# A change to a kernel

A Trainium2 kernel in raw Bass. Each change is traced through the code before it is run; then its result is given, and at the end why.

## The inputs

From the reference program:

~~~python
D_MODEL = 1024
BATCH = 1
SEQ = 128
DEPTH = 2
DEC_BATCH = 1
DEC_SEQ = 256
PAST_LEN = 128
GRID_W = 64
HEAD_DIM = 64
ROPE_BASE = 10000.0
QBLOCK = 128
A_HEADS = 8
A_KV_HEADS = 2
WINDOW = 128
B_HEADS = 8
B_DK = 64
B_DV = 64
RET_CHUNK = 128
C_HEADS = 16
NB_ROWS = 8
NB_COLS = 16
D_FF = 2816
N_EXPERTS = 8
TOP_K = 2
D_FF_EXPERT = 2816
N_EVEN = (DEPTH + 1) // 2
N_ODD = DEPTH // 2
EPS = 1e-6
NEG = -1e30
A_Q = A_HEADS * HEAD_DIM
A_KV = A_KV_HEADS * HEAD_DIM
B_QK = B_HEADS * B_DK
B_V = B_HEADS * B_DV
IN_EVEN = A_Q + 2 * A_KV + 2 * B_QK + 2 * B_V
MIX_EVEN = A_Q + B_V
C_W = C_HEADS * HEAD_DIM
kernel_name = 'hybrid_diffusion_prefix_step'
_drawn_inputs = setup_inputs
def setup_inputs(seed: int = 0) -> dict:
    key = jax.random.key(seed)
    ks = jax.random.split(key, 32)
    def nrm(i, shape, scale):
        return jax.random.normal(ks[i], shape, jnp.float32) * scale
    D = D_MODEL
    base = jnp.asarray(np.log(2.0 ** (5 + np.arange(B_HEADS)) - 1.0), jnp.float32)
    return {
        'x_prompt': nrm(0, (BATCH, SEQ, D), 1.0),
        'x_sample': nrm(1, (DEC_BATCH, DEC_SEQ, D), 1.0),
        'cache_a_k': nrm(2, (DEC_BATCH, N_EVEN, PAST_LEN, A_KV_HEADS, HEAD_DIM), 1.0),
        'cache_a_v': nrm(3, (DEC_BATCH, N_EVEN, PAST_LEN, A_KV_HEADS, HEAD_DIM), 1.0),
        'state_ret_fwd': nrm(4, (DEC_BATCH, N_EVEN, B_HEADS, B_DK, B_DV), 1.0),
        'state_ret_bwd': nrm(5, (DEC_BATCH, N_EVEN, B_HEADS, B_DK, B_DV), 1.0),
        'cache_c_k': nrm(6, (DEC_BATCH, N_ODD, PAST_LEN, C_HEADS, HEAD_DIM), 1.0),
        'cache_c_v': nrm(7, (DEC_BATCH, N_ODD, PAST_LEN, C_HEADS, HEAD_DIM), 1.0),
        'c': nrm(8, (DEC_BATCH, D), 1.0),
        'c_ctx': nrm(9, (D,), 1.0),
        'mod_w': nrm(10, (DEPTH, D, 6 * D), D ** -0.5),
        'mod_b': nrm(11, (DEPTH, 6 * D), 0.02),
        'norm1_g': 1.0 + nrm(12, (DEPTH, D), 0.02),
        'norm2_g': 1.0 + nrm(13, (DEPTH, D), 0.02),
        'final_g': 1.0 + nrm(14, (D,), 0.02),
        'ev_w_in': nrm(15, (N_EVEN, D, IN_EVEN), D ** -0.5),
        'ev_w_out': nrm(16, (N_EVEN, MIX_EVEN, D), MIX_EVEN ** -0.5),
        'ev_sink': nrm(17, (N_EVEN, A_HEADS), 0.5),
        'ev_ret_logit_fwd': base + nrm(18, (N_EVEN, B_HEADS), 0.1),
        'ev_ret_logit_bwd': base + nrm(19, (N_EVEN, B_HEADS), 0.1),
        'ev_ffn_w_gu': nrm(20, (N_EVEN, D, 2 * D_FF), D ** -0.5),
        'ev_ffn_w_down': nrm(21, (N_EVEN, D_FF, D), D_FF ** -0.5),
        'od_w_qkv': nrm(22, (N_ODD, D, 3 * C_W), D ** -0.5),
        'od_w_out': nrm(23, (N_ODD, C_W, D), C_W ** -0.5),
        'od_rpb': nrm(24, (N_ODD, C_HEADS, 2 * NB_ROWS - 1, 2 * NB_COLS - 1), 0.1),
        'od_w_router': nrm(25, (N_ODD, D, N_EXPERTS), D ** -0.5),
        'od_moe_w_gu': nrm(26, (N_ODD, N_EXPERTS, D, 2 * D_FF_EXPERT), D ** -0.5),
        'od_moe_w_down': nrm(27, (N_ODD, N_EXPERTS, D_FF_EXPERT, D), D_FF_EXPERT ** -0.5),
    }
def setup_inputs(seed=0):
    import zlib
    import numpy as np
    out = dict(_drawn_inputs(seed))
    spreads = {}
    factors = {'final_g': 7.888, 'ev_sink': 8.0, 'od_rpb': 3.055}
    for name, (base, spread) in spreads.items():
        noise = np.random.default_rng([zlib.crc32(name.encode()), seed]).standard_normal(out[name].shape)
        drawn = base * np.exp(spread * noise) if base else spread * noise
        out[name] = jnp.asarray(drawn.astype(out[name].dtype))
    for name, factor in factors.items():
        out[name] = (out[name] * factor).astype(out[name].dtype)
    return out
~~~

## The kernel

This version passes the check below. Parts that the changes do not touch are left out, as marked.

~~~python
from contextlib import ExitStack
import numpy as np
import concourse.bass as bass
from concourse import mybir
F32 = mybir.dt.float32
F32R = mybir.dt.float32r
I32 = mybir.dt.int32
U32 = mybir.dt.uint32
ALU = mybir.AluOpType
ACT = mybir.ActivationFunctionType
AX = mybir.AxisListType.X
P = 128
D = 1024
KD = D // P
T = 3
# ... lines 16 to 31 left out
HL = 3
BLK = 1024
SB = 4
FS = 512
# ... lines 36 to 44 left out
EB = GB + DB
# ... lines 46 to 48 left out
MOD_EARLY, MOD_PER = 2, 2
IN_BLOCKS = IN_EVEN * KD // BLK
B_OUT0 = B_MOD1 + MOD_CH * SB + IN_BLOCKS
N_MOD1, N_IN = [B_MOD1 + b for b in range(MOD_EARLY * SB)], []
while len(N_MOD1) + len(N_IN) < MOD_CH * SB + IN_BLOCKS:
    N_IN.append(B_MOD1 + len(N_MOD1) + len(N_IN))
    for _ in range(min(MOD_PER, MOD_CH * SB - len(N_MOD1))):
        N_MOD1.append(B_MOD1 + len(N_MOD1) + len(N_IN))
assert len(N_IN) == IN_BLOCKS and SB % MOD_PER == 0
B_FFN = B_OUT0 + 2 * SB
B_QKV = B_FFN + EB
B_OUT1 = B_QKV + 6 * SB
B_MOE = B_OUT1 + 2 * SB
assert IN_EVEN % 512 == 256 and EB % RAW == 0 and EB % HL == 0 and (MOD_STEP * SB) % RAW == 0
# ... lines 63 to 66 left out
for _name, _n in (("ident", P), ("ones", P), ("before", P), ("slots", T * P), ("experts", E), ("sel", 4 * P),
                  ("ropec", 2 * DH), ("ropes", 2 * DH), ("mask0", 2 * 3 * P), ("ahead", P), ("behind", P),
# ... lines 69 to 72 left out
def constants():
# ... lines 74 to 78 left out
    put("ident", np.eye(P))
# ... lines 80 to 84 left out
    for m, rows in enumerate(((0, 2, 4), (1, 3, 4), (0, 2, 4, 5), (1, 3, 4, 5))):
# ... lines 86 to 100 left out
    put("ahead", np.maximum(d, 0))
# ... lines 102 to 112 left out
def build(nc, a, outs):
# ... lines 114 to 119 left out
    with ExitStack() as ctx:
# ... lines 121 to 123 left out
        def sb(name, shape, dt=F32, at=None):
            n = 4 * int(np.prod(shape[1:]))
            n = (n + 31) // 32 * 32
            o = top[0] if at is None else at
            h = nc.alloc_sbuf_tensor_at(name, shape, dt, offset=o)
            if at is None:
# ... lines 130 to 136 left out
        whi = sb("whi", [P, HL, BLK], F32R)
        wlo = sb("wlo", [P, HL, BLK], F32R)
# ... lines 139 to 155 left out
        sg = sb("sg", [P, T, FS])
        ohT_more = sb("ohT_more", [P, T - 1, T * P], F32R, at=sg_at)
# ... lines 158 to 177 left out
        mst = sb("mst", [4, MOD_STEP, 512], at=mst_at)
# ... lines 179 to 221 left out
        rot = sb("rot", [P, 2, 640], at=kd_at)
        dm2 = sb("dm2", [P, B_HEADS, P], at=kd_at + 8 * 1024)
        gn = sb("gn", [P, T, B_W], at=kd_at)
        gn2 = sb("gn2", [P, T, B_W], at=kd_at + 4 * T * B_W)
        tmp_w = sb("tmp_w", [P, T, D], at=region)
# ... lines 227 to 234 left out
        ps = ctx.enter_context(nc.psum_tensor("ps", [P, 8, 512], F32))
# ... lines 236 to 239 left out
        ident = cst("ident")
# ... lines 241 to 244 left out
        pe_used = sem("pe_used")
# ... lines 246 to 271 left out
        gate_ev = sem("gate_ev")
# ... lines 273 to 323 left out
        gu_v = sem("gu_v")
        ft_ps = sem("ft_ps")
        ft_hi = sem("ft_hi")
        ft_lo = sem("ft_lo")
# ... lines 328 to 344 left out
        sc_v = sem("sc_v")
        stored = sem("stored")
        stored_sp = sem("stored_sp")
        def slot_h(b):
            return (b if b < B_MOE else b - B_MOE) % HL
        def slot_r(b):
            return (b if b < B_MOE else b - B_MOE) % RAW
        def conv_hi(act, b, n=None, loads=None):
            s, r = slot_r(b), slot_h(b)
            act.wait_ge(w_loaded[s], 16 * (b // RAW + 1) if loads is None else loads)
            act.wait_ge(pe_used, (b if n is None else n) + 1)
            nc.scalar.activation(whi[:, r, :], rawb[:, s, :], ACT.Copy).then_inc(hi_done, 1)
        def conv_lo(dve, b, n=None, loads=None):
            s, r = slot_r(b), slot_h(b)
            dve.wait_ge(hi_done, (b if n is None else n) + 1)
            nc.vector.tensor_tensor(wlo[:, r, :], rawb[:, s, :], whi[:, r, :].bitcast(F32),
                                    ALU.subtract).then_inc(lo_done, 1)
        class Ahead:
            def __init__(self, eng, conv, start):
                self.eng, self.conv, self.b = eng, conv, start
            def to(self, end):
                while self.b < end:
                    self.conv(self.eng, self.b)
                    self.b += 1
# ... lines 369 to 385 left out
        def chunks(numbers, ncols):
            out, at = [], 0
            for o in range(0, ncols, 512):
                n = min(512, ncols - o)
                k = KD * n // BLK
                out.append((numbers[at:at + k], o, n))
                at += k
            return out
        IN_CH = chunks(N_IN, IN_EVEN)
        QKV_CH = chunks(range(B_QKV, B_OUT1), 3 * C_W)
        OUT_CH = [chunks(range(B_OUT0, B_FFN), D), chunks(range(B_OUT1, B_MOE), D)]
        def mod_behind(b):
            return [i for i, m in enumerate(N_MOD1) if b < m <= b + MOD_PER and b + 1 in N_MOD1] if b in N_IN else []
        def mod_bank(c):
            return 4 + c if c < MOD_EARLY else 6 + c % 2
        def mod_buf(c):
            return mst[:, c, :] if c < MOD_EARLY else mst1[:, :]
        BEFORE = [sum(b % RAW == s for b in range(B_MOE)) for s in range(RAW)]
        def y_of(buf, i=0):
            end = DB * T * P - i * D
            return buf[:, :, :].rearrange("p a n -> p (a n)")[:, end - D:end]
        def turned(i):
            return ohT[:, :] if i == 0 else ohT_more[:, i - 1, :]
        G_END = {ph[2] + ph[3]: ph[0] for ph in FF_PH if ph[1] == 0}
# ... lines 410 to 415 stand in the diff
        OH_TURN = {GB + 5 + 2 * t: t for t in range(T)}
        ONE_HOT = GB + 10
        GATHER = {GB + 12: 0, GB + 14: 1}
        def down_bank(nt, t):
            return 2 * t if nt == T else 4 * (t + T - 1 - nt) if nt > 1 else 4
        def sc_inc(nt, i):
            return 1 if i < 6 * nt - 1 else 6 * (T - nt) + 1
        def ga_inc(nt, half):
            return 1 + 2 * (T - nt) if half == 0 else 1
        def y_at(nt, e, t):
            return e * T + (T + 1 - nt) + (t + 1)
        GM_DONE = [0, T * len(IN_CH)]
        block = ctx.enter_context(nc.Block())
        @block.sync
        def _(sp):
            def load(b, src, n=None):
                sp.wait_ge(lo_done, (b if n is None else n) + 1)
                view = rawb[:, slot_r(b), :]
                if len(src.shape) == 3:
                    view = view.rearrange("p (k n) -> p k n", n=src.shape[2])
                sp.dma_start(view, src).then_inc(w_loaded[slot_r(b)], 16)
            def load_mod1(b):
                c, i = b // SB, b % SB
                load(N_MOD1[b], kn(mod_w[1])[:, 2 * i:2 * i + 2, 512 * c:512 * (c + 1)])
            def load_chunks(ch, w):
                for bs, o, n in ch:
                    rows = BLK // n
                    for i, b in enumerate(bs):
                        load(b, kn(w)[:, i * rows:(i + 1) * rows, o:o + n])
                        for m in mod_behind(b):
                            load_mod1(m)
            def load_ff(b0, gu, down, n0=None):
                guv = kn(gu)
                for s, g, j, k, o, n in FF_PH:
                    rows = BLK // n
                    for i in range(k):
                        load(b0 + j + i, guv[:, i * rows:(i + 1) * rows, g * FF + o:g * FF + o + n],
                             None if n0 is None else n0 + (j + i))
                for j in range(DB):
                    load(b0 + GB + j, down[j * P:(j + 1) * P, :], None if n0 is None else n0 + (GB + j))
# ... lines 456 to 467 left out
            load_chunks(OUT_CH[0], w_out0[0])
            load_ff(B_FFN, w_gu[0], w_down[0])
            load_chunks(QKV_CH, w_qkv[0])
            load_chunks(OUT_CH[1], w_out1[0])
            sp.wait_ge(lo_done, B_MOE + RAW)
            with sp.Fori(0, E) as e:
                load_ff(B_MOE, moe_gu[0, bass.ds(e, 1)].rearrange("e d n -> (e d) n"),
                        moe_down[0, bass.ds(e, 1)].rearrange("e d n -> (e d) n"), n0=e * EB + B_MOE)
        @block.gpsimd
        def _(pool):
# ... lines 478 to 493 left out
            for d, src in enumerate((lg_f, lg_b)):
# ... lines 495 to 499 left out
            for d, src in enumerate((st_f, st_b)):
# ... lines 501 to 547 left out
            for d, dst in enumerate((new_f, new_b)):
# ... lines 549 to 597 left out
        def _(pe):
            def rows_bc(b, q, m, half):
                for part in (mr_hi, mr_lo):
                    mm = nc.tensor.matmul(ps[:, b, :], sel_r[q:q + 6, m * P:(m + 1) * P],
                                          part[q:q + 6, 512 * half:512 * (half + 1)], start=(part is mr_hi),
                                          stop=(part is mr_lo))
# ... lines 604 to 620 left out
            def turn_in(n, src, ready):
                for t in range(T):
# ... lines 623 to 625 left out
                    for kh in range(2):
                        for k in range(4):
                            mm = nc.tensor.transpose(ps[:, (2 * t) % 4 + kh, k * P:(k + 1) * P],
                                                     src(t, 4 * kh + k), ident)
                        mm.then_inc(tin_ps, 1)
            def norm(n, turn):
                norm_bc(n)
                turn_in(turn, lambda t, k: h[:, t, k * P:(k + 1) * P], lambda t: pe.wait_ge(h_rows, T * n + t + 1))
                norm_gate(n)
                pe.wait_ge(tin_lo, 6 * (turn + 1))
            def mod1(b):
                c, i = b // SB, b % SB
                pe.wait_ge(lo_done, N_MOD1[b] + 1 + RAW)
                if i == 0 and c >= MOD_EARLY + 2:
                    pe.wait_ge(mod_ev, MOD_STEP + MOD_CH + c - 1)
                elif i == 0 and c >= MOD_EARLY:
                    pe.wait_ge(gate_ev, 1)
                for kk in range(2):
                    k = 2 * i + kk
                    nc.tensor.matmul(ps[:, mod_bank(c), :], cs4[:, 4 * k:4 * k + P], wblk(whi, N_MOD1[b], 512)[:, kk, :],
                                     start=(k == 0), stop=False)
                    mm = nc.tensor.matmul(ps[:, mod_bank(c), :], cs4[:, 4 * k:4 * k + P],
                                          wblk(wlo, N_MOD1[b], 512)[:, kk, :], start=False, stop=(k == KD - 1))
                mm.then_inc(pe_used, 1)
            def dense(ch, base, gates=None):
                for c, (bs, o, n) in enumerate(ch):
                    if c == 1 and gates is not None:
                        pe.wait_ge(gate_ev, gates)
                    rows = BLK // n
                    for i, b in enumerate(bs):
                        pe.wait_ge(lo_done, b + 1 + RAW)
                        for kk in range(rows):
                            k = i * rows + kk
                            for t in range(T):
                                idx = T * c + t
                                if k == 0 and idx >= 6 and base is not None:
                                    pe.wait_ge(gm_ev, base + idx - 5)
                                mm = mm3(ps[:, idx % 6, 0:n], hT_hi[:, k, t * P:(t + 1) * P],
                                         hT_lo[:, k, t * P:(t + 1) * P], wblk(whi, b, n)[:, kk, :],
                                         wblk(wlo, b, n)[:, kk, :], k == 0, k == KD - 1)
                        mm.then_inc(pe_used, 1)
                        for m in mod_behind(b):
                            mod1(m)
            def attention(lay):
                npair, u0, p0, m0 = (4, 0, 0, 0) if lay == 0 else (8, 24, 4, 12)
                proj = proj0 if lay == 0 else proj1
                def prep(i):
                    if lay == 1 or i % 2 == 0:
# ... lines 674 to 676 left out
                        for c in range(4):
# ... lines 678 to 683 left out
                            mm = nc.tensor.transpose(ps[:, 4, c * P:(c + 1) * P], src, ident)
# ... lines 685 to 687 left out
                    for t in range(T):
                        mm = nc.tensor.transpose(ps[:, 5, t * P:(t + 1) * P], proj[:, t, P * i:P * (i + 1)], ident)
# ... lines 690 to 692 left out
                def scores(n):
# ... lines 694 to 701 left out
                    r = slice(DH * u, DH * (u + 1))
# ... lines 703 to 705 left out
                def turn_p(n):
# ... lines 707 to 711 left out
                    for c in range(nk):
                        mm = nc.tensor.transpose(ps[:, 2 + g % 2, c * P:(c + 1) * P],
                                                 s_p[:, g % 2, c * P:(c + 1) * P], ident)
                    mm.then_inc(at_pt, 1)
                def values(n):
# ... lines 717 to 730 left out
                    for c, v in enumerate(vs):
# ... lines 732 to 746 left out
            def retention():
                pe.wait_ge(at_done, 12)
                pe.wait_ge(kd_v, 4)
                for z, t in enumerate((0, 1, 0, 2)):
# ... lines 751 to 756 left out
                def turn(i):
                    if i:
                        pe.wait_ge(r_q, 2 * i)
                        pe.wait_ge(r_qd, i)
                    for o, bank in ((O_QR, 0), (O_KR, 1)):
                        for t in range(T):
                            mm = nc.tensor.transpose(ps[:, bank, t * P:(t + 1) * P],
                                                     proj0[:, t, o + P * i:o + P * (i + 1)], ident)
                    mm.then_inc(r_tr, 1)
                def att(j):
                    i, u = j // 2, j % 2
                    r = slice(DH * u, DH * (u + 1))
# ... lines 769 to 776 left out
                def out(j):
                    i, u = j // 2, j % 2
                    r = slice(DH * u, DH * (u + 1))
# ... lines 780 to 785 left out
                                              proj0[:, t, O_VR + DH * j:O_VR + DH * (j + 1)], start=True, stop=(t == 0))
                        if t:
                            sf, sb_ = (S0, SS) if t == 1 else (SS, S0)
                            c = (t - 1) * P
                            if t == 1 and j:
                                pe.wait_ge(r_o, j)
                            nc.tensor.matmul(o, rqd[r, i % 2, 0, c:c + P], sf[r, 0, i, :], start=False, stop=False)
                            mm = nc.tensor.matmul(o, rqd[r, i % 2, 1, c:c + P], sb_[r, 1, i, :], start=False, stop=True)
                    mm.then_inc(r_o, 1)
                pe.wait_ge(up_ev, 2)
                pe.wait_ge(ss_v, 2)
                turn(0)
                for j in range(9):
                    if j < 8:
                        att(j)
                        if j % 2 == 1 and j < 7:
                            turn(j // 2 + 1)
                    if j >= 1:
                        out(j - 1)
            def feed(nt, b0, n0, u, between=None):
                def at(v):
                    return v if u is None else u * (T * NS) + v
                def inc(t):
                    return 1 if t < nt - 1 else T - nt + 1
# ... lines 810 to 830 stand in the diff
                        pe.wait_ge(gate_ev, 2)
                    for i in range(nb):
                        begin(j + i)
                        for kk in range(rows):
                            k = i * rows + kk
                            for t in range(nt):
                                if k == 0 and s:
                                    pe.wait_ge(gu_v if g else sg_a, at(T * (s - 1) + t + 1))
                                mm = mm3(ps[:, nt * g + t, 0:n], hT_hi[:, k, t * P:(t + 1) * P],
                                         hT_lo[:, k, t * P:(t + 1) * P], wblk(whi, b0 + j + i, n)[:, kk, :],
                                         wblk(wlo, b0 + j + i, n)[:, kk, :], k == 0, k == KD - 1)
                        mm.then_inc(pe_used, 1)
                for j in range(DB):
                    begin(GB + j)
                    w_hi, w_lo = (wblk(w, b0 + GB + j, 512) for w in (whi, wlo))
                    for t in range(nt):
                        if j == 0:
                            pe.wait_ge(sg_a, at(T * NS))
                            if nt == T and t:
                                pe.wait_ge(gu_v, at(T * (NS - 1) + 2 * t - 1))
                        if j % 4 == 0:
                            pe.wait_ge(ft_lo, at(T * (j // 4) + t + 1))
                        for half in range(2):
# ... lines 854 to 856 left out
                    mm.then_inc(pe_used, 1)
# ... lines 858 to 864 left out
            def scatter(i, m, half):
                o = ps[:, 6 + half, :]
                yc = slice(512 * half, 512 * (half + 1))
                nc.tensor.matmul(o, turned(i)[:, m * P:(m + 1) * P], y_of(fT_hi, i)[:, yc], start=True, stop=False)
                return nc.tensor.matmul(o, turned(i)[:, m * P:(m + 1) * P], y_of(fT_lo, i)[:, yc], start=False, stop=True)
            def scatter_last(nt, e, i, within=True):
                if i == 0:
                    pe.wait_ge(y_lo, y_at(nt, e, -1))
                if i == 3 and within:
                    pe.wait_ge(ft_lo, (e + 1) * (T * NS) + T)
                pe.wait_ge(sc_v, e * 18 + max(i - 1, 0))
                scatter(0, i // 2, i % 2).then_inc(sc_ps, sc_inc(nt, i))
            def expert(nt, e):
                if nt > 1:
                    pe.wait_ge(sc_v, e * 18)
# ... lines 880 to 883 left out
                def between(b):
# ... lines 885 to 887 left out
                    if t < nt:
                        pe.wait_ge(ft_lo, (e + 1) * (T * NS) + T * NS)
                        if t > 1:
                            pe.wait_ge(oht_ev, e * T + (t - 1))
                        for m in range(T):
                            mm = nc.tensor.transpose(ps[:, 6 + t % 2, m * P:(m + 1) * P], oh[:, m, t * P:(t + 1) * P], ident)
# ... lines 894 to 898 left out
                feed(nt, B_MOE, e * EB + B_MOE, e + 1, between)
                for t in range(nt - 1):
                    pe.wait_ge(y_lo, y_at(nt, e, t))
                    for m in range(T):
                        for half in range(2):
# ... lines 904 to 906 left out
                            else:
                                pe.wait_ge(sc_v, e * 18 + (i - 1))
# ... lines 909 to 911 left out
            nc.tensor.transpose(ps[:, 6, 0:16], crow[:, :], ident[0:16, 0:16]).then_inc(cc_t, 1)
            pe.wait_ge(cs_lo, 1)
            with pe.Fori(0, MOD_CH // MOD_STEP) as it:
                for c in range(MOD_STEP):
                    for i in range(SB):
# ... lines 917 to 926 left out
                        mm.then_inc(pe_used, 1)
# ... lines 928 to 931 left out
            dense(IN_CH, 0, 1)
# ... lines 933 to 942 left out
            dense(OUT_CH[0], None)
# ... lines 944 to 946 left out
            dense(QKV_CH, GM_DONE[1], 3)
# ... lines 948 to 952 left out
            dense(OUT_CH[1], None)
# ... lines 954 to 961 left out
            pe.wait_ge(gate_ev, 4)
            for t in range(T):
                for m in range(t + 1):
                    mm = nc.tensor.matmul(ps[:, 3 + t, 0:E], cst("before") if m == t else cst("ones"), msk[:, m, :],
                                          start=(m == 0), stop=(m == t))
# ... lines 967 to 986 left out
        def _(act):
# ... lines 988 to 1010 left out
            def norm(n, turn):
                norm_stats(n)
                turn_in(turn)
                act.wait_ge(gate_ps, n + 1)
                nc.scalar.activation(gate[:, :, :], ps[:, 4:8, :].rearrange("p (a b) n -> p a (b n)", a=2), ACT.Copy)\
                    .then_inc(gate_ev, 1)
            def mod1(b):
                ahead.to(N_MOD1[b] + 1 + HL)
                c = b // SB
                if b % SB == SB - 1:
                    act.wait_ge(pe_used, N_MOD1[b] + 1 + HL)
                    act.wait_ge(mod_out, 16 * (MOD_CH // MOD_STEP + (c if c >= MOD_EARLY else 0)))
                    nc.scalar.activation(mod_buf(c), ps[0:4, mod_bank(c), :], ACT.Copy).then_inc(mod_ev, 1)
            def dense(ch, base, proj, extra=None):
                for c, (bs, o, n) in enumerate(ch):
                    for b in bs:
                        ahead.to(min(b + HL + (b != ch[-1][0][-1]), B_MOE))
                        if b == bs[-1] and proj is not None:
                            for t in range(T):
                                idx = T * c + t
                                act.wait_ge(pe_used, b + 1 + HL)
                                nc.scalar.activation(proj[:, t, o:o + n], ps[:, idx % 6, 0:n], ACT.Copy).then_inc(gm_ev, 1)
                        ahead.to(min(b + 1 + HL, B_MOE))
                        for m in mod_behind(b):
                            mod1(m)
                    if extra is not None:
                        extra(c)
            def tables(c):
# ... lines 1039 to 1044 left out
                if 1 <= c <= 2:
                    for hd in range(4 * (c - 1), 4 * c):
                        nc.scalar.activation(dm[:, hd, :], cst("ahead"), ACT.Exp, scale=logd[:, 1, hd:hd + 1])
# ... lines 1048 to 1089 left out
                        exps(n)
                        if lay == 0 and n % 2 == 1:
                            m = n // 2
                            act.wait_ge(at_zs, m + 1)
                            nc.scalar.activation(a_es[:, m % 3, :], a_es[:, m % 3, :], ACT.Exp).then_inc(at_es, 1)
                    if n % 6 == 3 and n // 6 + 1 < npair:
                        prep(n // 6 + 1)
            def retention():
                act.wait_ge(u_ps, 3)
                for d, z in ((0, 0), (1, 2)):
                    nc.scalar.activation(up[:, d, :, :], ps[:, z, 0:4 * DH].rearrange("p (a b) -> p a b", b=DH), ACT.Copy)\
                        .then_inc(up_ev, 1)
                for i in range(4):
                    act.wait_ge(r_tr, i + 1)
                    nc.scalar.activation(rqT[:, i % 2, :], ps[:, 0, 0:T * P], ACT.Copy).then_inc(r_q, 1)
                    nc.scalar.activation(rkT[:, i % 2, :], ps[:, 1, 0:T * P], ACT.Copy, scale=SCALE).then_inc(r_q, 1)
                for t in range(T):
                    nc.scalar.activation(proj0[:, t, O_GR:], proj0[:, t, O_GR:], ACT.Silu).then_inc(gn_a, 1)
                act.wait_ge(gn_v, 1)
                nc.scalar.activation(gst[:, 2, :, :], gst[:, 1, :, :], ACT.Sqrt).then_inc(gn_a, 1)
            def feed(nt, b0, n0, u, conv, between=None):
                def at(v):
                    return v if u is None else u * (T * NS) + v
# ... lines 1113 to 1129 stand in the diff
                        act.wait_ge(pe_used, b0 + b + HL if n0 is None else n0 + (b + HL))
                        for t in range(nt):
                            nc.scalar.activation(sg[:, t, 0:n], ps[:, t, 0:n], ACT.Silu).then_inc(sg_a, inc(t))
                    if between is not None:
                        between(b)
            def loop_conv(e):
                done = [HL]
                def to(end, next_too=False):
                    while done[0] < (end if next_too else min(end, EB)):
                        j = done[0]
                        conv_hi(act, B_MOE + j, e * EB + (B_MOE + j),
                                (e * (EB // RAW) + (BEFORE[j % RAW] + j // RAW + 1)) * 16)
                        done[0] += 1
                return to
            def gathered(t, half, n, inc):
                act.wait_ge(ga_ps, n)
                nc.scalar.activation(hT_hi[:, 4 * half:4 * half + 4, t * P:(t + 1) * P],
                                     ps[:, 6 + half, :].rearrange("p (k n) -> p k n", n=P), ACT.Copy).then_inc(ga_hi, inc)
            def take_y(nt, e, t):
                own = t >= 0
                act.wait_ge(pe_used, e * EB + (B_MOE + HL + (EB if own else 0)))
                b = down_bank(nt, t) if own else 4
                nc.scalar.activation(y_of(fT_hi, nt - 1 - t if own else 0),
                                     ps[:, b:b + 2, :].rearrange("p a n -> p (a n)"), ACT.Copy)\
                    .then_inc(y_hi, 1 if own else T + 1 - nt)
            def expert(nt, e):
# ... lines 1156 to 1158 left out
                def between(b):
# ... lines 1160 to 1169 left out
                feed(nt, B_MOE, e * EB + B_MOE, e + 1, conv, between)
                for t in range(nt - 1):
                    take_y(nt, e, t)
                with act.If(e < E - 1):
                    conv(EB + HL, next_too=True)
# ... lines 1175 to 1179 left out
            with act.Fori(0, MOD_CH // MOD_STEP) as it:
# ... lines 1181 to 1183 left out
                for c in range(MOD_STEP):
                    while j < min((c + 1) * SB + HL, MOD_STEP * SB):
                        conv(j)
                        j += 1
                    act.wait_ge(pe_used, it * (MOD_STEP * SB) + ((c + 1) * SB + HL))
# ... lines 1189 to 1191 left out
            ahead = Ahead(act, conv_hi, B_MOD1)
# ... lines 1193 to 1196 left out
            dense(IN_CH, 0, proj0, tables)
# ... lines 1198 to 1203 left out
            dense(OUT_CH[0], None, None)
            norm(1, 2)
            feed(T, B_FFN, None, None, lambda end: ahead.to(min(B_FFN + end, B_MOE)))
            split_rows(2)
            ahead.to(B_QKV + HL)
            norm(2, 3)
            dense(QKV_CH, GM_DONE[1], proj1)
# ... lines 1211 to 1213 left out
            dense(OUT_CH[1], None, None)
# ... lines 1215 to 1219 left out
            act.wait_ge(pe_used, B_MOE + HL)
            for j in range(HL):
                conv_hi(act, B_MOE + j, None, (BEFORE[j] + 1) * 16)
# ... lines 1223 to 1238 left out
        def _(dve):
# ... lines 1240 to 1251 left out
                chain(nc.vector.reciprocal(st[:, 9:12], st[:, 6:9]))
                if n == 4:
                    dve.wait_ge(g_in, 16 * (n + 1))
                for t in range(T):
                    kind = min(t, 1)
                    if n < 4:
                        dve.wait_ge(bc_ps, 2 * n + kind + 1)
                    by = gbc[:, :] if n == 4 else ps[:, 4 * kind:4 * kind + 2, :].rearrange("p a n -> p (a n)")
                    ins = nc.vector.scalar_tensor_tensor(out=h[:, t, :], in0=x[:, t, :], scalar=st[:, 9 + t:10 + t],
                                                         in1=by, op0=ALU.mult, op1=ALU.mult)
                    if n == 4:
                        ins.then_inc(h_rows, 1)
                        continue
                    chain(ins)
                    nc.vector.tensor_tensor(h[:, t, :], h[:, t, :], ps[:, 4 * kind + 2:4 * kind + 4, :]
                                            .rearrange("p a n -> p (a n)"), ALU.add).then_inc(h_rows, 1)
            def turn_in(n):
                for t in range(T):
                    for kh in range(2):
                        dve.wait_ge(tin_hi, 6 * n + 2 * t + kh + 1)
                        sl = (slice(None), slice(4 * kh, 4 * kh + 4), slice(t * P, (t + 1) * P))
                        nc.vector.tensor_tensor(hT_lo[sl], ps[:, (2 * t) % 4 + kh, :].rearrange("p (k n) -> p k n", n=P),
                                                hT_hi[sl].bitcast(F32), ALU.subtract).then_inc(tin_lo, 1)
# ... lines 1275 to 1293 stand in the diff
            def tables(c):
                if c == 0:
                    dve.wait_ge(lg_in, 96)
                    dve.wait_ge(more_in, 16)
                    nc.vector.scalar_tensor_tensor(out=lgt[:, :, :], in0=lg[:, :, :], scalar=-1.0, in1=lg[:, :, :],
                                                   op0=ALU.mult, op1=ALU.max).then_inc(tb_v, 1)
                    chain(nc.vector.tensor_scalar(logd[:, :, :], lg[:, :, :], 0.0, None, ALU.min))
                if c == 1:
                    dve.wait_ge(tb_a, 1)
                    chain(nc.vector.tensor_tensor(logd[:, :, :], logd[:, :, :], lgt[:, :, :], ALU.subtract))
                    for d in range(2):
                        ins = nc.vector.tensor_scalar(kdec[:, d, :], logd[:, 1 + d, :], cst("kcol")[:, d:d + 1], None,
                                                      ALU.mult)
                    ins.then_inc(tb_v, 1)
                if c in (2, 3):
                    rotary(c - 1)
                if c == 3:
                    double_keys()
                if c != 4:
                    return
                dve.wait_ge(tb_a, 2)
                def over_heads(name):
                    return cst(name).unsqueeze(1).to_broadcast([P, B_HEADS, P])
                chain(nc.vector.tensor_tensor(dm[:, :, :], dm[:, :, :], over_heads("is_ahead"), ALU.mult))
# ... lines 1318 to 1336 left out
            def double_keys():
                dve.wait_ge(kv_in, 48)
                for c, src in enumerate((ck0[:, :], proj0[:, 1, O_KA:O_VA], proj0[:, 2, O_KA:O_VA], proj0[:, 0, O_KA:O_VA])):
# ... lines 1340 to 1393 left out
            def retention():
                for z, (d, t) in enumerate(((0, 0), (0, 1), (1, 0), (1, 2))):
# ... lines 1396 to 1422 left out
                dve.wait_ge(r_o, 8)
                def heads(ap):
                    return ap.rearrange("p (n d) -> p n d", d=DH)
                for t in range(T):
                    chain(nc.vector.tensor_reduce(gst[:, 0, t, :], heads(ps[:, 5 + t, :]), AX, ALU.add))
                chain(nc.vector.tensor_scalar(gst[:, 0, :, :], gst[:, 0, :, :], 1.0 / DH, None, ALU.mult))
                for t in range(T):
                    mean = gst[:, 0, t, :].unsqueeze(2).to_broadcast([P, 8, DH])
                    chain(nc.vector.tensor_tensor(heads(gn[:, t, :]), heads(ps[:, 5 + t, :]), mean, ALU.subtract))
                chain(nc.vector.tensor_tensor(gn2[:, :, :], gn[:, :, :], gn[:, :, :], ALU.mult))
                for t in range(T):
                    chain(nc.vector.tensor_reduce(gst[:, 1, t, :], heads(gn2[:, t, :]), AX, ALU.add))
                nc.vector.tensor_scalar(gst[:, 1, :, :], gst[:, 1, :, :], 1.0 / DH, EPS, ALU.mult, ALU.add).then_inc(gn_v, 1)
                dve.wait_ge(gn_a, 4)
                chain(nc.vector.reciprocal(gst[:, 3, :, :], gst[:, 2, :, :]))
                for t in range(T):
                    rs = gst[:, 3, t, :].unsqueeze(2).to_broadcast([P, 8, DH])
                    chain(nc.vector.tensor_tensor(heads(gn[:, t, :]), heads(gn[:, t, :]), rs, ALU.mult))
                    nc.vector.tensor_tensor(proj0[:, t, O_QR:O_KR], gn[:, t, :], proj0[:, t, O_GR:], ALU.mult)\
                        .then_inc(mix_done, 1)
            def feed(nt, n0, u, conv, between=None):
                def at(v):
                    return v if u is None else u * (T * NS) + v
# ... lines 1446 to 1453 stand in the diff
                                                .rearrange("p (c m) -> p c m", m=P), fT_hi[sl].bitcast(F32),
                                                ALU.subtract).then_inc(ft_lo, inc(t))
                def times_up(b):
                    s, n = U_END[b], WIDTH[U_END[b]]
                    dve.wait_ge(pe_used, n0 + (b + HL))
                    for t in range(nt):
                        dve.wait_ge(sg_a, at(T * s + t + 1))
# ... lines 1461 to 1472 stand in the diff
                    if between is not None:
                        between(b)
            def loop_conv(e):
                done = [HL]
                def to(end, next_too=False):
                    while done[0] < (end if next_too else min(end, EB)):
                        conv_lo(dve, B_MOE + done[0], e * EB + (B_MOE + done[0]))
                        done[0] += 1
                return to
            def one_hot(e):
                for m in range(T):
                    ins = nc.vector.tensor_scalar(oh[:, m, :], cst("slots"), posm[:, m, bass.ds(e, 1)], None, ALU.is_equal)
                ins.then_inc(oh_v, 1)
            def gathered(t, half, n, inc):
                dve.wait_ge(ga_hi, n)
                sl = (slice(None), slice(4 * half, 4 * half + 4), slice(t * P, (t + 1) * P))
                nc.vector.tensor_tensor(hT_lo[sl], ps[:, 6 + half, :].rearrange("p (k n) -> p k n", n=P),
                                        hT_hi[sl].bitcast(F32), ALU.subtract).then_inc(ga_lo, inc)
            def scattered(nt, e, i, m, half, col):
                dve.wait_ge(sc_ps, e * 18 + (i + 1))
                cols = slice(512 * half, 512 * (half + 1))
                nc.vector.scalar_tensor_tensor(out=acc[:, m, cols], in0=ps[:, 6 + half, :],
                                               scalar=comb[:, m, bass.ds(col, 1)], in1=acc[:, m, cols],
                                               op0=ALU.mult, op1=ALU.add).then_inc(sc_v, sc_inc(nt, i))
# ... lines 1497 to 1502 left out
            def expert(nt, e):
# ... lines 1504 to 1506 left out
                def between(b):
# ... lines 1508 to 1518 left out
                feed(nt, e * EB + B_MOE, e + 1, conv, between)
# ... lines 1520 to 1524 left out
                with dve.If(e < E - 1):
                    conv(EB + HL, next_too=True)
# ... lines 1527 to 1556 left out
                chain(nc.vector.tensor_copy(counts[:, :], ps[0:1, 6, 0:E]))
                chain(nc.vector.memset(ohT[:, :].bitcast(F32), 0.0))
                nc.vector.memset(first[:, 1:2], 0.0).then_inc(routed, 1)
            nc.vector.memset(mrow[:, :], 0.0).then_inc(mr_z, 1)
            nc.vector.memset(first[:, 0:1], 0.0).then_inc(lo_done, RAW)
            nc.vector.memset(first[:, 1:2], 0.0).then_inc(pe_used, HL)
            nc.vector.memset(first[:, 2:3], 0.0).then_inc(mst_free, 1)
            nc.vector.memset(first[:, 3:4], 0.0).then_inc(mod_ev, MOD_STEP)
            nc.vector.memset(cs4[:, :].bitcast(F32), 0.0).then_inc(cs_zero, 1)
            dve.wait_ge(cs_hi, 1)
            nc.vector.tensor_tensor(cs_by_k[:, :, 2:4], ccol[:, :].rearrange("p (a k) -> p k a", a=2),
                                    cs_by_k[:, :, 0:2].bitcast(F32), ALU.subtract).then_inc(cs_lo, 1)
            with dve.Fori(0, MOD_CH // MOD_STEP) as it:
                for j in range(MOD_STEP * SB):
                    conv_lo(dve, j, it * (MOD_STEP * SB) + j)
            ahead = Ahead(dve, conv_lo, B_MOD1)
            ahead.to(N_MOD1[MOD_EARLY * SB - 1] + 1 + HL)
            dve.wait_ge(ones_in, 48)
            scale_rows(0)
            split_rows(0)
            norm(0, 0)
            dense(IN_CH, tables)
            attention(0)
            retention()
# ... lines 1581 to 1608 stand in the diff
            one_hot(0)
            for j in range(HL):
                conv_lo(dve, B_MOE + j)
            for half in range(2):
                gathered(0, half, half + 1, 1)
            with dve.Fori(0, E) as e:
                n_tok = dve.value_load(counts[0:1, bass.ds(e, 1)], min_val=0, max_val=T * P)
                with dve.If(n_tok < P + 1):
                    expert(1, e)
                with dve.Else():
                    with dve.If(n_tok < 2 * P + 1):
                        expert(2, e)
                    with dve.Else():
                        expert(3, e)
                    dve.nop()
            split_y(T, E, -1)
            for i in range(6):
                scattered(T, E, i, i // 2, i % 2, E)
            dve.wait_ge(gate_ev, 4)
            dve.wait_ge(sc_v, E * 18 + 6)
            for t in range(T):
                chain(nc.vector.tensor_tensor(acc[:, t, :], acc[:, t, :], gate[:, min(t, 1), :], ALU.mult))
                nc.vector.tensor_tensor(x[:, t, :], x[:, t, :], acc[:, t, :], ALU.add).then_inc(x_upd, 1)
# ... lines 1632 to 1638 left out
def kernel(**inputs):
# ... lines 1640 to 1649 left out
    outs = [nc.dram_tensor(f"out_{i}", shape, F32, kind="ExternalOutput").ap() for i, shape in enumerate(_OUTS)]
# ... lines 1651 to 1653 left out
~~~

## The check

Each version is built for the chip and then run in the instruction-level simulator with its race detector on. The run must end, and the outputs must be finite and agree with the reference within bounds. A version can fail by a data race, a semaphore race, a deadlock, NaN or inf, wrong values, a read of memory that it has not written, or a refusal by the build. The simulator fills memory that was never written with NaN and refuses most reads of bytes that still belong to an earlier tile.

## Change 1, to the kernel above

~~~diff
--- before.py
+++ after.py
@@ -410,6 +410,9 @@
         U_END = {ph[2] + ph[3]: ph[0] for ph in FF_PH if ph[1] == 1}
         TURN = {ph[2] + ph[3] - 1: ph[0] - 1 for ph in FF_PH if ph[1] == 0 and ph[0]}
         TURN[GB + 3] = NS - 1
+        def turned_at(b, nt):
+            return [(TURN[b], t) for t in range(min(nt, 2)) if b in TURN] + \
+                   [(TURN[b - 1], 2) for _ in range(nt - 2) if b - 1 in TURN]
         WIDTH = {ph[0]: ph[5] for ph in FF_PH}
         Y_LAST = 1
         SCATTER = {b: i for i, b in enumerate((4, 6, 8, 13, 15, 17))}
@@ -810,21 +813,20 @@
                 def begin(b):
                     if between is not None:
                         between(b)
-                    if b in TURN:
-                        turn(TURN[b])
+                    for s, t in turned_at(b, nt):
+                        turn(s, t)
                     pe.wait_ge(lo_done, b0 + b + 1 + RAW if n0 is None else n0 + (b + 1 + RAW))
-                def turn(s):
-                    for t in range(nt):
-                        q = s * nt + t
-                        pe.wait_ge(gu_v, at(T * s + t + 1))
-                        if s < 2 and between is not None:
-                            pe.wait_ge(sc_v, (u - 1) * 18 + 3 * (s + 1))
-                        if q >= 2:
-                            ls, lt = divmod(q - 2, nt)
-                            pe.wait_ge(ft_lo, at(T * ls + lt + 1))
-                        for c in range(WIDTH[s] // P):
-                            mm = nc.tensor.transpose(ps[:, 6 + q % 2, c * P:(c + 1) * P], sg[:, t, c * P:(c + 1) * P], ident)
-                        mm.then_inc(ft_ps, inc(t))
+                def turn(s, t):
+                    q = s * nt + t
+                    pe.wait_ge(gu_v, at(T * s + t + 1))
+                    if s < 2 and between is not None:
+                        pe.wait_ge(sc_v, (u - 1) * 18 + 3 * (s + 1))
+                    if q >= 2:
+                        ls, lt = divmod(q - 2, nt)
+                        pe.wait_ge(ft_lo, at(T * ls + lt + 1))
+                    for c in range(WIDTH[s] // P):
+                        mm = nc.tensor.transpose(ps[:, 6 + q % 2, c * P:(c + 1) * P], sg[:, t, c * P:(c + 1) * P], ident)
+                    mm.then_inc(ft_ps, inc(t))
                 for s, g, j, nb, o, n in FF_PH:
                     rows = BLK // n
                     if g and not s and between is None:
@@ -1113,17 +1115,17 @@
                 def inc(t):
                     return 1 if t < nt - 1 else T - nt + 1
                 def turned(b):
-                    s, n = TURN[b], WIDTH[TURN[b]]
-                    for t in range(nt):
+                    for s, t in turned_at(b, nt):
+                        n = WIDTH[s]
                         act.wait_ge(ft_ps, at(T * s + t + 1))
                         nc.scalar.activation(fT_hi[:, 4 * s:4 * s + n // P, t * P:(t + 1) * P],
                                              ps[:, 6 + (s * nt + t) % 2, 0:n].rearrange("p (c m) -> p c m", m=P),
                                              ACT.Copy).then_inc(ft_hi, inc(t))
                 for b in range(EB):
-                    if b in TURN and nt > 1:
+                    if nt > 1:
                         turned(b)
                     conv(b + HL)
-                    if b in TURN and nt == 1:
+                    if nt == 1:
                         turned(b)
                     if b in G_END:
                         s, n = G_END[b], WIDTH[G_END[b]]
@@ -1275,19 +1277,19 @@
             def norm(n, turn):
                 norm_rows(n)
                 turn_in(turn)
-            def dense(ch, extra=None):
-                for c, (bs, o, n) in enumerate(ch):
-                    for b in bs:
-                        ahead.to(min((N_MOD1[mod_behind(b)[-1]] if mod_behind(b) else b) + 1 + HL, B_MOE))
+            def dense(ch, extra=None, n=None):
+                for c, (bs, o, w) in enumerate(ch):
+                    last = min((N_MOD1[mod_behind(bs[-1])[-1]] if mod_behind(bs[-1]) else bs[-1]) + 1 + HL, B_MOE)
+                    if n is not None:
+                        ahead.to(min(bs[-1] + HL, B_MOE))
+                        if c == 0:
+                            dve.wait_ge(gate_ev, n + 1)
+                        for t in range(T):
+                            dve.wait_ge(pe_used, bs[-1] + 1 + HL)
+                            add_to_x(t, slice(o, o + w), ps[:, T * c + t, 0:w])
+                    ahead.to(last)
                     if extra is not None:
                         extra(c)
-            def residual(ch, n):
-                dve.wait_ge(gate_ev, n + 1)
-                for c, (bs, o, w) in enumerate(ch):
-                    for t in range(T):
-                        idx = T * c + t
-                        dve.wait_ge(pe_used, bs[-1] + 1 + HL)
-                        add_to_x(t, slice(o, o + w), ps[:, idx, 0:w])
             def add_to_x(t, cols, src):
                 chain(nc.vector.tensor_tensor(tmp_w[:, t, cols], src, gate[:, min(t, 1), cols], ALU.mult))
                 nc.vector.tensor_tensor(x[:, t, cols], x[:, t, cols], tmp_w[:, t, cols], ALU.add).then_inc(x_upd, 1)
@@ -1446,8 +1448,8 @@
                 def inc(t):
                     return 1 if t < nt - 1 else T - nt + 1
                 def turned(b):
-                    s, n = TURN[b], WIDTH[TURN[b]]
-                    for t in range(nt):
+                    for s, t in turned_at(b, nt):
+                        n = WIDTH[s]
                         dve.wait_ge(ft_hi, at(T * s + t + 1))
                         sl = (slice(None), slice(4 * s, 4 * s + n // P), slice(t * P, (t + 1) * P))
                         nc.vector.tensor_tensor(fT_lo[sl], ps[:, 6 + (s * nt + t) % 2, 0:n]
@@ -1461,12 +1463,12 @@
                         nc.vector.tensor_tensor(sg[:, t, 0:n], sg[:, t, 0:n], ps[:, nt + t, 0:n], ALU.mult)\
                             .then_inc(gu_v, inc(t))
                 for b in range(EB):
-                    if b in TURN and nt > 1:
+                    if nt > 1:
                         turned(b)
                     if b in U_END and nt > 1:
                         times_up(b)
                     conv(b + HL)
-                    if b in TURN and nt == 1:
+                    if nt == 1:
                         turned(b)
                     if b in U_END and nt == 1:
                         times_up(b)
@@ -1581,28 +1583,27 @@
             turn_in(1)
             scale_rows(1)
             split_rows(1)
-            dense(OUT_CH[0])
             dve.wait_ge(mod_out, 16 * (MOD_CH // MOD_STEP + MOD_CH))
-            residual(OUT_CH[0], 0)
+            dense(OUT_CH[0], n=0)
             norm(1, 2)
             dve.wait_ge(stored, 16 * 6)
             scale_rows(2)
             feed(T, B_FFN, None, lambda end: ahead.to(min(B_FFN + end, B_MOE)))
             split_rows(2)
-            ahead.to(B_QKV + HL)
+            ahead.to(B_QKV + HL - 1)
             dve.wait_ge(gate_ev, 2)
             for t in range(T):
                 for half in range(2):
                     dve.wait_ge(pe_used, B_FFN + EB + HL)
                     add_to_x(t, slice(512 * half, 512 * (half + 1)), ps[:, 2 * t + half, :])
+            ahead.to(B_QKV + HL)
             norm(2, 3)
             dense(QKV_CH)
             attention(1)
             turn_in(4)
             scale_rows(3)
             split_rows(3)
-            dense(OUT_CH[1])
-            residual(OUT_CH[1], 2)
+            dense(OUT_CH[1], n=2)
             norm(3, 5)
             nc.vector.memset(posm[:, :, E:], 0.0)
             route()
~~~

### Trace

1. Hunks in order.
   - New `turned_at(b, nt)`: maps a block to (phase, tile) pairs; tiles 0 and 1 stay at block b, tile 2 moves to the block after.
   - PE `begin`/`turn`: the turn is per tile; banks 6 and 7, `sg`, `ft_ps`, `gu_v`, `sc_v`, `ft_lo`.
   - ACT `turned`: same schedule; banks 6/7 to `fT_hi`, `ft_hi`.
   - DVE `dense`: conversion per chunk, residual folded in; `pe_used`, `gate_ev`, `x_upd`, `tmp_w`, `x`, banks 0-5.
   - DVE `turned` and the feed loop: `fT_lo`, `ft_lo`.
   - Main DVE line: the `mod_out` wait moves before `dense(OUT_CH[0], n=0)`; the FFN residual moves before the last `ahead.to(B_QKV + HL)`; `dense(OUT_CH[1], n=2)`.

2. Block numbers. `FF_PH` is left out. 2816 columns in pieces of `FS` = 512 give 5 full phases and one of 256. With 1024/512 = 2 rows per block, a full gate phase is 4 blocks, GB = 44 and EB = 66. If phases run in order with gate before up, as `G_END`, `U_END` and the `if k == 0 and s` waits suggest, gate ends are 4, 12, 20, 28, 36, 42 and up ends 8, 16, 24, 32, 40, 44. TURN is {11:0, 19:1, 27:2, 35:3, 41:4, 47:5}. For nt = 3 tile 2 goes to 12, 20, 28, 36, 42, 48. For nt = 2, `range(0)` is empty and both tiles stay. For nt = 1, `range(-1)` is empty. The `if` clauses guard the dictionary lookups.

3. Does ACT overwrite `sg` before PE has transposed tile 2? At b = 12 `G_END` makes ACT write `sg[:, t, 0:n]` after `pe_used` reaches 12 blocks. That formerly covered the reads, since the turn came before block 11's matmuls. The tile 2 transpose now follows block 11, so `pe_used` no longer covers it. ACT runs `turned(12)` first, though, which waits `ft_ps >= at(3)`, and `ft_ps` is incremented by the last transpose of tile 2. TensorE matmuls complete in program order per the Trainium skill's page "TensorE: Matmul & The Clock Gate". At b = 42, ACT waits `ft_ps` for (4,2), value 15, before the phase 5 write. Ordered on first, middle and last trips.

4. Is DVE's in-place multiply ordered? `times_up(16)` waits `sg_a` for phase 1, which follows that ACT write. It is.

5. Banks 6/7. Phase 0 gives q = 0, 1, 2 in banks 6, 7, 6. Tile 2 waits `ft_lo` for q = 0, value 1. Phase 1 tile 0 is q = 3, bank 7, and waits for q = 1. q = 17 in phase 5 waits for q = 15, value 16. `ft_lo` follows DVE's read, which follows `ft_hi`; both readers are done before each overwrite, and ACT and DVE do not read one bank together. The index `(s * nt + t) % 2` is the same on all three engines.

6. Could tile 2 form a cycle? PE at `begin(12)` needs `gu_v` 3 (DVE b = 8) and `ft_lo` 1 (DVE b = 11). ACT at b = 12 needs the transpose; DVE at b = 12 needs `ft_hi`. Block 12 itself needs its own lo conversion, made at b = 10 by `conv(13)`. Block 14's hi conversion at ACT b = 12 needs only block 11. No cycle here, and b = 42 and 48 have the same shape.

7. Scatter and one-hot traffic. `SCATTER` blocks 13, 15, 17 come after 12. Scatter 3 waits `ft_lo` at `(e + 1) * (T * NS) + T`, made by DVE `turned(12)`, before its own `between(13)`. Turn phase 1 at 19/20 waits for 6 scatters, the last at 17. `OH_TURN` starts at 49 and waits for all 18 `ft_lo`; the last comes at 48. `ohT_more` shares `sg`'s space, but the same full `ft_lo` wait precedes those turns. The ACT and DVE `between` bodies are left out; the printed keys place none of their work in 12 or 48.

8. Down projection: j = 4 is block 48 and waits for phase 1; j = 20 at block 64 waits for phase 5, turned by 48. Earlier phases are done too. Closed.

9. DVE `dense` without n: is an intermediate conversion lost? `Ahead.to` runs sequentially to a maximum, and the blocks behind a middle input block are numbered below `bs[-1]`. The sequence is identical. The width is renamed `w`, so it does not shadow n.

10. `dense(OUT_CH[0], n=0)`: let o = B_OUT0. Chunk 0 has last block o+3; `ahead.to(o+6)` converts through o+5, whose hi conversion needs block o+2. DVE then waits `pe_used >= o+4+HL`, needing block o+3, whose lo is ready. PE can finish, so there is no circular wait. The last chunk converts through o+9, waits for block o+7, then converts o+10.

11. New concurrency: DVE reads banks 0-2 while PE writes chunk 1 to `ps[:, idx % 6]`, idx 3-5. Banks are disjoint, so no collision. After chunk 1 PE enters `norm_bc`, whose waits are left out; the order and total of `x_upd` increments are unchanged, and the residual was never ordered before that by anything else printed.

12. Could `tmp_w` at `region` overlap `hT`, still read by chunk 1? The offsets are left out. In the old second residual, conversion was capped at B_MOE, so it was ordered only after block B_MOE-4. Its `tmp_w` writes already overlapped matmuls of k = 2..7 reading `hT_hi` and `hT_lo`. With the race detector on, an alias with those slices would have shown; chunk 1's reads of k = 0, 1, which the new overlap adds, are not covered by that, but new sharing is not likely. `mst1` is guarded by the `mod_out` wait, now before.

13. Is that earlier `mod_out` wait satisfiable? After the early 8, 40 mod blocks at 2 per input block use 20 of 22 input blocks, so all precede OUT_CH[0]. ACT's last mod copy does not need PE's use of an OUT block. `gate_ev` 1 and 3 are set by the earlier norms, and the gate buffer is next written in a norm needing the new x.

14. FFN residual: feed already ended at `ahead.to(B_QKV + HL - 1)`, so the first call does nothing. Each add waits for all EB blocks; the remaining conversion follows and nothing before `norm(2, 3)` on PE's FFN path needs it.

15. The riskiest new access is ACT's `sg` write at b = 12 against PE's late tile 2 transpose; `act.wait_ge(ft_ps, at(T * s + t + 1))` in `turned(12)` closes it. The overlapped residual closes through disjoint banks and the `pe_used` wait. Remaining doubt lies in unprinted `between` bodies and offsets. The forecast is a pass.

Verdict before the run: it passes the check (chance of passing: 86 in 100).

### Result

The version passed the check.

## Why change 1 passed

A near version deadlocked:

~~~text
DeadlockException: Deadlock detected!
simulate(): machine quiescent with 61 timeline(s) still parked — deadlock:
  core 0 I-11296: parked on SemWait { wait: SyncWait { sync_type: semaphore, id: 141, ant_name: Some("x_upd"), wait_mode: sem_ge_imm, wait_value: Some(16), wait_reg: None }, receive_overhead_ns: 8 }
  core 0 I-1364: parked on SemWait { wait: SyncWait { sync_type: semaphore, id: 141, ant_name: Some("x_upd"), wait_mode: sem_ge_imm, wait_value: Some(18), wait_reg: None }, receive_overhead_ns: 8 }
[cut]
~~~

From that version to this one:

~~~diff
--- before.py
+++ after.py
@@ -1282,5 +1282,5 @@
                     last = min((N_MOD1[mod_behind(bs[-1])[-1]] if mod_behind(bs[-1]) else bs[-1]) + 1 + HL, B_MOE)
                     if n is not None:
-                        ahead.to(min(last - 1, B_MOE))
+                        ahead.to(min(bs[-1] + HL, B_MOE))
                         if c == 0:
                             dve.wait_ge(gate_ev, n + 1)
~~~

The fragile place is the last chunk of `OUT_CH[1]`, where DVE must convert the last block before waiting for PE to consume it. Each chunk has 4 blocks, so here `bs[-1]` is B_MOE-1. `ahead.to(min(bs[-1] + HL, B_MOE))` gives min(B_MOE+2, B_MOE) = B_MOE, and `to` stops below its end, so block B_MOE-1 is converted. PE's `pe.wait_ge(lo_done, b + 1 + RAW)` can then be met, and so can DVE's wait for `pe_used` >= B_MOE+HL.

The near version wrote `min(last - 1, B_MOE)`. `last` was already capped at B_MOE, so the call ended at B_MOE-1. DVE waited for block B_MOE-1 to be used, and PE waited for the conversion that stood later on DVE's own queue. In the other output chunks `last - 1` equals `bs[-1] + HL`, so only this one broke.

The message fits. The adds shown give `x_upd` 6 for the first output projection, 6 for the FFN and 3 for chunk 0, so 15, and the parked waits ask for 16 and 18. The part shown does not name the DVE/PE pair; the count places the stop at the last chunk of `OUT_CH[1]`, and the one line that differs decides whether its last block is converted. The deciding rule comes from the code: a block is converted before the same engine waits for its use.

The trace in hindsight. The forecast was right. Step 10 came nearest: it shows that conversion precedes the `pe_used` wait, but it runs only `OUT_CH[0]`, where the cap at B_MOE does not act. `OUT_CH[1]`, whose final chunk decides the case, was not run by hand. Step 15 calls the late `sg` transpose riskiest and rests the residual on banks and the `pe_used` wait, without the `ahead.to` before it. Steps 2, 7, 11 and 12 lean on unprinted `FF_PH`, `between` bodies, `norm_bc` waits and buffer offsets. On the branches that it ran, the pass settles in the simulator the doubts about the delayed turns, the earlier `mod_out` wait and `tmp_w` sharing; no run on a chip is shown.

To carry over. When a wait for a block's consumption moves into a loop that converts blocks ahead on the same engine, evaluate the conversion bound for the final chunk with its cap, and check that it still covers the block being waited for.
